# Earlier adaLN weight loads and a new unit order around the layer-1 pool mixer

A Trainium2 kernel in raw Bass, reviewed for correctness before it was run.

## The reference

~~~python
import jax, jax.numpy as jnp
from jax import lax
import numpy as np
D_MODEL = 1024
BATCH = 1
SEQ = 128
DEPTH = 2
DEC_BATCH = 1
DEC_SEQ = 512
PAST_LEN = 128
GRID_W = 64
N_MIXERS = 2
N_ATTN_LAYERS = (DEPTH + N_MIXERS - 1) // N_MIXERS
N_POOL_LAYERS = DEPTH // N_MIXERS
N_HEADS = 8
N_KV_HEADS = 2
HEAD_DIM = 128
GROUP = N_HEADS // N_KV_HEADS
QKV_DIM = (N_HEADS + 2 * N_KV_HEADS) * HEAD_DIM
ROPE_AXIS_DIM = HEAD_DIM // 2
ROPE_THETA = 10000.0
Q_BLOCK = 128
POOL_WINDOWS = (2, 4, 8, 16)
N_POOL_GROUPS = 4
POOL_GROUP_DIM = D_MODEL // N_POOL_GROUPS
PEER_HEADS = 8
PEER_N_KEYS = 128
PEER_N_EXPERTS = PEER_N_KEYS * PEER_N_KEYS
PEER_TOPK = 16
PEER_QUERY_DIM = 256
PEER_HALF = PEER_QUERY_DIM // 2
PEER_BLOCK = 128
EPS = 1e-6
kernel_name = "hybrid_dit_gqa_pool_peer_step"
def rmsnorm(x, g):
    xf = x.astype(jnp.float32)
    y = xf * lax.rsqrt(jnp.mean(xf * xf, axis=-1, keepdims=True) + EPS)
    return y.astype(x.dtype) * g
def adaln(cond, w, b):
    m = jax.nn.silu(cond) @ w + b
    return jnp.split(m, 6, axis=-1)
def modulate(x, g, shift, scale):
    return rmsnorm(x, g) * (1.0 + scale) + shift
def grid_rope_tables(n):
    rows = n // GRID_W
    row = jnp.repeat(jnp.arange(rows), GRID_W).astype(jnp.float32)
    col = jnp.tile(jnp.arange(GRID_W), rows).astype(jnp.float32)
    half = ROPE_AXIS_DIM // 2
    inv = jnp.power(ROPE_THETA, -jnp.arange(half, dtype=jnp.float32) / half)
    ar = row[:, None] * inv[None, :]
    ac = col[:, None] * inv[None, :]
    return (jnp.cos(ar), jnp.sin(ar), jnp.cos(ac), jnp.sin(ac))
def rotate(x, cos, sin):
    half = x.shape[-1] // 2
    cos = cos[:, None, :].astype(x.dtype)
    sin = sin[:, None, :].astype(x.dtype)
    x1, x2 = x[..., :half], x[..., half:]
    return jnp.concatenate([x1 * cos - x2 * sin, x1 * sin + x2 * cos], axis=-1)
def apply_rope2d(x, tables):
    cr, sr, cc, sc = tables
    return jnp.concatenate([rotate(x[..., :ROPE_AXIS_DIM], cr, sr),
                            rotate(x[..., ROPE_AXIS_DIM:], cc, sc)], axis=-1)
def qkv_proj(h, w_qkv, q_g, k_g):
    b, s, _ = h.shape
    qkv = h @ w_qkv
    nq = N_HEADS * HEAD_DIM
    nk = N_KV_HEADS * HEAD_DIM
    q = qkv[..., :nq].reshape(b, s, N_HEADS, HEAD_DIM)
    k = qkv[..., nq:nq + nk].reshape(b, s, N_KV_HEADS, HEAD_DIM)
    v = qkv[..., nq + nk:].reshape(b, s, N_KV_HEADS, HEAD_DIM)
    return rmsnorm(q, q_g), rmsnorm(k, k_g), v
def block_attention(q, k, v):
    b, s = q.shape[:2]
    nb = s // Q_BLOCK
    qb = q.reshape(b, nb, Q_BLOCK, N_KV_HEADS, GROUP, HEAD_DIM).transpose(1, 0, 2, 3, 4, 5)
    scale = HEAD_DIM ** -0.5
    def one(qi):
        sc = jnp.einsum('bqkgd,btkd->bkgqt', qi, k).astype(jnp.float32) * scale
        p = jax.nn.softmax(sc, axis=-1).astype(v.dtype)
        return jnp.einsum('bkgqt,btkd->bqkgd', p, v)
    o = lax.map(one, qb)
    return o.transpose(1, 0, 2, 3, 4, 5).reshape(b, s, N_HEADS * HEAD_DIM)
def pool_mixer(h, w, scale):
    b, s, _ = h.shape
    hf = h.astype(jnp.float32)
    t = jnp.arange(s)
    outs = []
    for j, win in enumerate(POOL_WINDOWS):
        xg = hf[..., j * POOL_GROUP_DIM:(j + 1) * POOL_GROUP_DIM]
        cs = jnp.concatenate([jnp.zeros((b, 1, POOL_GROUP_DIM), jnp.float32), jnp.cumsum(xg, axis=1)], axis=1)
        lo = jnp.clip(t - win // 2, 0, s)
        hi = jnp.clip(t + win // 2, 0, s)
        mean = (cs[:, hi] - cs[:, lo]) / (hi - lo).astype(jnp.float32)[None, :, None]
        outs.append((mean - xg).astype(h.dtype) @ w[j])
    return jnp.concatenate(outs, axis=-1) * scale
def peer(h, wq, keys, u, v):
    b, s, d = h.shape
    x = h.reshape(-1, d)
    t = x.shape[0]
    q = (x @ wq).reshape(t, PEER_HEADS, 2, PEER_HALF)
    sc = jnp.einsum('thpc,hpnc->thpn', q, keys).astype(jnp.float32)
    s_top, i_top = lax.top_k(sc, PEER_TOPK)
    cand = (s_top[:, :, 0, :, None] + s_top[:, :, 1, None, :]).reshape(t, PEER_HEADS, PEER_TOPK * PEER_TOPK)
    cs, ci = lax.top_k(cand, PEER_TOPK)
    i1 = jnp.take_along_axis(i_top[:, :, 0], ci // PEER_TOPK, axis=-1)
    i2 = jnp.take_along_axis(i_top[:, :, 1], ci % PEER_TOPK, axis=-1)
    idx = i1 * PEER_N_KEYS + i2
    g = jax.nn.softmax(cs, axis=-1).astype(h.dtype)
    nb = t // PEER_BLOCK
    xb = x.reshape(nb, PEER_BLOCK, d)
    ib = idx.reshape(nb, PEER_BLOCK, PEER_HEADS, PEER_TOPK)
    gb = g.reshape(nb, PEER_BLOCK, PEER_HEADS, PEER_TOPK)
    def one(args):
        xi, ii, gi = args
        a = jnp.einsum('thkd,td->thk', u[ii], xi)
        act = jax.nn.gelu(a, approximate=False) * gi
        return jnp.einsum('thk,thkd->td', act, v[ii])
    out = lax.map(one, (xb, ib, gb))
    return out.reshape(b, s, d)
def setup_inputs(seed: int = 0) -> dict:
    key = jax.random.key(seed)
    ks = jax.random.split(key, 24)
    f32 = jnp.float32
    nrm = lambda k, shp: jax.random.normal(k, shp, f32)
    return {
        "x_prompt": nrm(ks[0], (BATCH, SEQ, D_MODEL)),
        "x_sample": nrm(ks[1], (DEC_BATCH, DEC_SEQ, D_MODEL)),
        "cache_k": nrm(ks[2], (DEC_BATCH, N_ATTN_LAYERS, PAST_LEN, N_KV_HEADS, HEAD_DIM)),
        "cache_v": nrm(ks[3], (DEC_BATCH, N_ATTN_LAYERS, PAST_LEN, N_KV_HEADS, HEAD_DIM)),
        "c": nrm(ks[4], (DEC_BATCH, D_MODEL)),
        "c_ctx": nrm(ks[5], (D_MODEL,)),
        "ada_w": nrm(ks[6], (DEPTH, D_MODEL, 6 * D_MODEL)) * (0.5 * D_MODEL ** -0.5),
        "ada_b": nrm(ks[7], (DEPTH, 6 * D_MODEL)) * 0.02,
        "norm_mix_g": 1.0 + 0.1 * nrm(ks[8], (DEPTH, D_MODEL)),
        "norm_ffn_g": 1.0 + 0.1 * nrm(ks[9], (DEPTH, D_MODEL)),
        "final_norm_g": 1.0 + 0.1 * nrm(ks[10], (D_MODEL,)),
        "attn_w_qkv": nrm(ks[11], (N_ATTN_LAYERS, D_MODEL, QKV_DIM)) * D_MODEL ** -0.5,
        "attn_q_norm_g": 1.0 + 0.1 * nrm(ks[12], (N_ATTN_LAYERS, HEAD_DIM)),
        "attn_k_norm_g": 1.0 + 0.1 * nrm(ks[13], (N_ATTN_LAYERS, HEAD_DIM)),
        "attn_w_o": nrm(ks[14], (N_ATTN_LAYERS, N_HEADS * HEAD_DIM, D_MODEL)) * (N_HEADS * HEAD_DIM) ** -0.5,
        "pool_w": nrm(ks[15], (N_POOL_LAYERS, N_POOL_GROUPS, POOL_GROUP_DIM, POOL_GROUP_DIM)) * POOL_GROUP_DIM ** -0.5,
        "pool_scale": 1.0 + 0.1 * nrm(ks[16], (N_POOL_LAYERS, D_MODEL)),
        "peer_wq": nrm(ks[17], (DEPTH, D_MODEL, PEER_HEADS * PEER_QUERY_DIM)) * D_MODEL ** -0.5,
        "peer_keys": nrm(ks[18], (DEPTH, PEER_HEADS, 2, PEER_N_KEYS, PEER_HALF)) * PEER_HALF ** -0.5,
        "peer_u": nrm(ks[19], (DEPTH, PEER_N_EXPERTS, D_MODEL)) * D_MODEL ** -0.5,
        "peer_v": nrm(ks[20], (DEPTH, PEER_N_EXPERTS, D_MODEL)),
    }
def reference(x_prompt, x_sample, cache_k, cache_v, c, c_ctx, ada_w, ada_b, norm_mix_g, norm_ffn_g,
              final_norm_g, attn_w_qkv, attn_q_norm_g, attn_k_norm_g, attn_w_o, pool_w, pool_scale,
              peer_wq, peer_keys, peer_u, peer_v):
    x = x_prompt
    new_k_list = []
    new_v_list = []
    for i in range(DEPTH):
        sh1, sc1, g1, sh2, sc2, g2 = adaln(c_ctx, ada_w[i], ada_b[i])
        h = modulate(x, norm_mix_g[i], sh1, sc1)
        j = i // N_MIXERS
        if i % N_MIXERS == 0:
            q, k, v = qkv_proj(h, attn_w_qkv[j], attn_q_norm_g[j], attn_k_norm_g[j])
            new_k_list.append(k)
            new_v_list.append(v)
            mix = block_attention(q, k, v) @ attn_w_o[j]
        else:
            mix = pool_mixer(h, pool_w[j], pool_scale[j])
        x = x + g1 * mix
        h = modulate(x, norm_ffn_g[i], sh2, sc2)
        x = x + g2 * peer(h, peer_wq[i], peer_keys[i], peer_u[i], peer_v[i])
    y_prompt = rmsnorm(x, final_norm_g)
    new_k = jnp.stack(new_k_list, axis=1)
    new_v = jnp.stack(new_v_list, axis=1)
    x = x_sample
    tables = grid_rope_tables(x_sample.shape[1])
    for i in range(DEPTH):
        sh1, sc1, g1, sh2, sc2, g2 = [m[:, None, :] for m in adaln(c, ada_w[i], ada_b[i])]
        h = modulate(x, norm_mix_g[i], sh1, sc1)
        j = i // N_MIXERS
        if i % N_MIXERS == 0:
            q, k, v = qkv_proj(h, attn_w_qkv[j], attn_q_norm_g[j], attn_k_norm_g[j])
            q = apply_rope2d(q, tables)
            k = apply_rope2d(k, tables)
            k_all = jnp.concatenate([cache_k[:, j], k], axis=1)
            v_all = jnp.concatenate([cache_v[:, j], v], axis=1)
            mix = block_attention(q, k_all, v_all) @ attn_w_o[j]
        else:
            mix = pool_mixer(h, pool_w[j], pool_scale[j])
        x = x + g1 * mix
        h = modulate(x, norm_ffn_g[i], sh2, sc2)
        x = x + g2 * peer(h, peer_wq[i], peer_keys[i], peer_u[i], peer_v[i])
    y_sample = rmsnorm(x, final_norm_g)
    return (y_prompt, y_sample, new_k, new_v)
_drawn_inputs = setup_inputs
def setup_inputs(seed=0):
    import zlib
    import numpy as np
    out = dict(_drawn_inputs(seed))
    spreads = {}
    factors = {'attn_q_norm_g': 2.679}
    for name, (base, spread) in spreads.items():
        noise = np.random.default_rng([zlib.crc32(name.encode()), seed]).standard_normal(out[name].shape)
        drawn = base * np.exp(spread * noise) if base else spread * noise
        out[name] = __import__('jax').numpy.asarray(drawn.astype(out[name].dtype))
    for name, factor in factors.items():
        out[name] = (out[name] * factor).astype(out[name].dtype)
    return out
~~~

## The kernel before

This version passed the check below.

Parts that the change does not touch are left out, as marked.

~~~python
from contextlib import ExitStack
import numpy as np
import concourse.bass as bass
from concourse import mybir
ALU = mybir.AluOpType
ACT = mybir.ActivationFunctionType
AX = mybir.AxisListType
F32 = mybir.dt.float32
U32 = mybir.dt.uint32
U16 = mybir.dt.uint16
F16 = mybir.dt.float16
P = 128
D = 1024
K = D // P
DEPTH = 2
TS, TP = 512, 128
T = TS + TP
TILES = T // P
SEGS = ((0, TS), (TS, T))
NH, NKV, HD = 8, 2, 128
KT = (P + TS) // P
SCALE = HD ** -0.5
EPS = 1e-6
WINDOWS = (2, 4, 8, 16)
PH, NKEY, TOPK = 8, 128, 16
HP = 2 * PH
BLOCKS = ((0, 1, 16), (1, 2, 8), (3, 4, 4), (7, 9, 2))
CANDS = sum(n * w for _, n, w in BLOCKS)
NCAND = CANDS - 1
NE = NKEY * NKEY
CH = 512
NADA = 6 * D // CH
NMIX = 2 * D // CH
PAD = 8
PW = PAD + TS + 2 * PAD + TP + PAD
PSEG = ((PAD, PAD + TS), (3 * PAD + TS, 3 * PAD + T))
LOWEST = -3.0e38
GT = 2
DT = TILES - GT
TD = DT * P
NG = GT * P
RING = 8
GROUP = 8
GROUPS = NKEY // GROUP
ITERS = GROUPS // 2
ROWS = NG // ITERS
PER = ROWS // GROUP
PAIRS = NKEY // 2
XCUT = 4
XK = K // XCUT
TB = 64
HOT = 8
SLOTS = 3
HALF = PH // 2
TH = T // 2
QG = NH // 2
UNITS = 2 * TILES
CHUNKS = 4 * TILES
SCR = 3
NSLOT = P // HOT
ALL_SLOTS = DT * NSLOT
FIRST_HOT = 3
PER_UNIT = 8
LAG = 4
AHEAD = 2
HH = HOT // 2
ACT_RESTS = 4
PACE = 7
GSCALE = float(2 ** 14)
F32R = mybir.dt.float32r
O_C = 0
O_B = O_C + 2 * K
O_G = O_B + DEPTH * 6 * K
O_H = O_G + 5 * K
O_PS = O_H + 2
N_SMALL = O_PS + K
C_ID, C_ONE, C_ROT, C_IO, C_SEL = 0, P, 2 * P, 3 * P, 4 * P
C_TH = C_SEL + 2
C_RT = C_TH + TOPK
N_RT = sum(w - 1 for w in WINDOWS)
N_CONST = C_RT + N_RT
CG = 4
CW = P // CG
ADA_FIRST = [(0, j) for j in range(NMIX)]
ADA_MID = [(0, j) for j in range(NMIX, 5 * D // CH)]
ADA_LATER = ([(0, j) for j in range(5 * D // CH, NADA)] + [(1, j) for j in range(3 * D // CH)],
             [(1, j) for j in range(5 * D // CH, NADA)])
EARLY = [("ada",) + a for a in ADA_FIRST[2:]]
ADA_POOL = [(1, j) for j in range(3 * D // CH, 5 * D // CH)]
def order_of_units():
    def norm(i):
        return [(("norm", i), "A"), (("ntok", i), "A"), (("nrow", i), "A")]
    def ada(some, i):
        return ([(("ada",) + some[i], "A")] if i < len(some) else []) + ([(("adat",) + some[i - 1], "A")] if i else [])
    first = lambda kind, j: ((kind,) + ADA_FIRST[j], "M")
    o = [first("ada", 0), first("ada", 1), first("adat", 0), (("norm", 0), "A"), first("ada", 2), (("ntok", 0), "A"),
         first("adat", 1), first("ada", 3), (("nrow", 0), "N"), first("adat", 2), first("adat", 3)]
    o += [(("proj", NH), "A"), (("proj", NH + 1), "A"), (("hsum", NH), "A"), (("v", 0), "A"), (("hsum", NH + 1), "A")]
    o += [(("v", t), "A") for t in range(1, TILES)]
    for h in range(NH):
        o.append((("proj", h), "A"))
        if h == QG:
            o.append((("qsum", 0), "M"))
        if h == QG + 1:
            o.append((("qtok", 0), "M"))
        o += [(("rot", NH + i), "D") for i in range(NKV)] if h == 0 else [(("rot", h - 1), "D")]
    o += [(("qsum", 1), "M"), (("rot", NH - 1), "D"), (("qtok", 1), "M")]
    n_att = NH * TILES
    for n in range(n_att + 3):
        if n < n_att:
            o.append((("score", n), "A"))
        if n % TILES == 4 and n // TILES < len(ADA_MID):
            o.append((("ada",) + ADA_MID[n // TILES], "M"))
        if n and n % TILES == 0 and n // TILES <= len(ADA_MID):
            o.append((("adat",) + ADA_MID[n // TILES - 1], "M"))
        if n >= 3 and (n - 3) % TILES == TILES - 1:
            o.append((("pv", (n - 3) // TILES), "M"))
        if 2 <= n < n_att + 2:
            o.append((("pt", n - 2), "T"))
    o += [(("wo", m), "D") for m in range(K)]
    for L in range(DEPTH):
        if L:
            o += norm(2)
            for i in range(len(ADA_POOL) + 1):
                o += [(("pool", m), "D") for m in range(2 * i, min(2 * i + 2, K))] + ada(ADA_POOL, i)
        o += norm(2 * L + 1)
        o += [(("experts", L), "X")]
        o += [(("ob", L, m), "D") for m in range(K)]
    o += norm(4)
    return o
def chunk_at(t, p):
    return p if t % 2 == 0 else 3 - p
def place_of(t, j):
    return chunk_at(t, j)
def half_at(t, p):
    return p if t % 2 == 0 else 1 - p
def route_order(L):
    late = [("ada",) + a for a in ADA_LATER[L]]
    done = []
    def next_ada():
        if len(done) >= len(late):
            return []
        unit = late[len(done)]
        done.append(unit)
        return [unit] + ([("adat",) + done[-2][1:]] if len(done) > 1 else [])
    o = []
    for u in range(-1, UNITS):
        for r in range(PER_UNIT):
            c, part = 2 * u + 2 + r // 4, r % 4
            if c < CHUNKS:
                o.append(("wq", L, c // 4, chunk_at(c // 4, c % 4), part))
                if c and part < 2:
                    o.append((("turn", "score")[part], L, c - 1))
            elif c == CHUNKS and part < 2:
                o.append((("turn", "score")[part], L, c - 1))
            if u % 2 == 0 and u >= 2 and r == 3:
                o.append(("exp", L, u // 2 - 1))
            if u % 2 and 3 <= u < 2 * DT + 3 and r == 0:
                o.append(("picks", L, (u - 3) // 2))
            q = PER_UNIT * (u - FIRST_HOT) + r
            if 0 <= q - LAG < ALL_SLOTS:
                g = q - LAG
                o.append(("gates", L, g))
                if g % (NSLOT // 2) == NSLOT // 2 - 1:
                    o.append(("store", L, g // NSLOT, g // (NSLOT // 2) % 2))
            if 0 <= q - AHEAD < ALL_SLOTS:
                o.append(("rest", L, q - AHEAD))
            if L == 0 and 4 <= u < UNITS - 1 and r == PER_UNIT - 1 or u == UNITS - 1 and r % 2:
                o += next_ada()
    while len(done) < len(late):
        o += next_ada()
    return o + [("adat",) + late[-1][1:], ("htok", L)]
def build(nc, ins, outs):
    xT_d, small_d, const_d, trig_d, ck_d, cv_d, ada_d, qkv_d, wo_d, pw_d, wq_d, keys_d, u_d, v_d, uT_d, vP_d = ins
    y_d, nk_d, nv_d = outs
    ORDER = order_of_units()
    A, Dn, Tn, Mn, Nn = {}, {}, {}, {}, {}
    BEFORE, R, R_END = {}, {}, {}
    for name, cls in ORDER:
        if cls == "X":
            BEFORE[name[1]] = len(A)
            for unit in route_order(name[1]):
                if unit[0] in ("ada", "adat"):
                    R[unit] = len(R)
                if unit[0] == "wq" and unit[4] == 3:
                    R[unit[0:4]] = len(R)
            R_END[name[1]] = len(R)
            continue
        table = {"A": A, "D": Dn, "T": Tn, "M": Mn, "N": Nn}[cls]
        table[name] = len(table)
    chunks = [(("ada",) + a, ("ada",) + a) for a in ADA_FIRST[:2]]
    chunks += [(("qkv", 2), ("v", TILES - 1)), (("qkv", 0), ("proj", 3)), (("qkv", 1), ("proj", 7))]
    chunks += [(("ada",) + a, ("ada",) + a) for a in ADA_MID]
    chunks += [(("wo", 0), ("wo", 3)), (("wo", 1), ("wo", 7))]
    LAST_LOAD, SHARED = {}, {}
    for L in range(DEPTH):
        if L:
            chunks += [(("pool",), ("pool", K - 1)), (("ada",) + ADA_POOL[-1], ("ada",) + ADA_POOL[-1])]
        held = None
        for unit in route_order(L):
# ... lines 201 to 205 left out
            elif unit[0] == "wq":
                chunks.append((unit[0:4], unit[0:4]))
                held = unit[3]
            elif unit[0] == "ada":
                chunks.append((unit, unit))
                held = None
        LAST_LOAD[len(chunks) - 1] = L
    CN = {c[0]: n for n, c in enumerate(chunks)}
    for unit, first_use in SHARED.items():
        CN[unit] = CN[first_use]
    QUERY = [c[0] for c in chunks if c[0][0] == "wq"]
    USE = {c[0]: c[1] for c in chunks}
    HALVES = {}
# ... lines 219 to 223 left out
    SECOND = {}
    for L in range(DEPTH):
        for unit in route_order(L):
            if unit[0] == "wq" and unit[4] == 1:
                SECOND[unit[0:4]] = len(SECOND) + 1
    with ExitStack() as ctx:
        def sb(name, shape, dt=F32, where=None):
            return (where or ctx).enter_context(nc.sbuf_tensor(name, shape, dt))
        def sem(name):
            return ctx.enter_context(nc.semaphore(name))
        bankA = [ctx.enter_context(nc.psum_tensor(f"bankA{i}", [P, 1024], F32)) for i in range(2)]
        bankD = [ctx.enter_context(nc.psum_tensor(f"bankD{i}", [P, 1024], F32)) for i in range(2)]
        gates_d = nc.dram_tensor("gates_scratch", [TD // TB, P, NKEY, TB], F32).ap()
# ... lines 237 to 259 left out
        with ExitStack() as front:
            std = sb("std", [P, T], where=front)
            keys = sb("keys", [P, HP, NKEY], where=front)
            adar = sb("adar", [P, 2, CH], where=front)
            wch = sb("wch", [P, 2, K * CH], where=front)
# ... lines 265 to 284 left out
            QT, OT = qT[:, 0:NH, :], qT[:, NH:2 * NH, :]
# ... lines 286 to 294 left out
            PT = sq[:, :, :].rearrange("p k t -> p (k t)").rearrange("p (b j q) -> p b j q", b=2, j=KT)
            with ExitStack() as rt:
                gbuf = sb("gbuf", [P, 2, NKEY, TB], where=rt)
                hot = sb("hot", [P, SLOTS, HOT, 2, P], F16, where=rt)
                parts = sb("parts", [P, SLOTS, 2, HOT, P], F16, where=rt)
                mask = sb("mask", [P, 2, HALF, TOPK, TOPK], F16, where=rt)
                against = sb("against", [P, 2, TOPK * TOPK], F16, where=rt)
                ci16 = sb("ci16", [P, HALF * TOPK], U16, where=rt)
                sc = sb("sc", [P, SCR, 4, NKEY], where=rt)
                sc2 = sb("sc2", [P, 8, NKEY], where=rt)
                cand = sb("cand", [P, HALF, CANDS], where=rt)
                top = sb("top", [P, 2, HALF, TOPK], where=rt)
# ... lines 307 to 316 left out
            with ExitStack() as pl:
                pads = sb("pads", [P, K, PW], where=pl)
                win2 = sb("win2", [P, 2, 2, PW], where=pl)
                adap = sb("adap", [P, len(ADA_POOL) - 1, K * CH], where=pl)
            with ExitStack() as dn:
                uraw = sb("uraw", [P, 2, 2 * D], where=dn)
# ... lines 323 to 338 left out
        num16 = actg[:, :].bitcast(F16).rearrange("p (t j two) -> p t j two", j=2, two=2)
        early_buf = [qT[:, :, :].rearrange("p h t -> p (h t)")[:, i * K * CH:(i + 1) * K * CH] for i in range(len(EARLY))]
        wflat = wch[:, :, :].rearrange("p b n -> p (b n)")
        ngp = TD // TB * 4 * TB
# ... lines 343 to 366 left out
        chunk_ready = [sem(f"chunk_ready{i}") for i in range(2)]
        early_ready = [sem(f"early_ready{i}") for i in range(len(EARLY))]
        adap_ready = [sem(f"adap_ready{i}") for i in range(len(ADA_POOL) - 1)]
        row_ready = [sem(f"row_ready{i}") for i in range(RING)]
        a_full = sem("a_full")
# ... lines 372 to 430 left out
        vl_ready = sem("vl_ready")
        a_done = sem("a_done")
        gelu_ready = sem("gelu_ready")
        wm_ready = sem("wm_ready")
# ... lines 435 to 454 left out
        NSPLIT = NH + NKV + 2
        QFIRST = NKV + 2
# ... lines 457 to 481 left out
        def _(sp):
            def source(name):
                if name[0] == "ada":
                    return ada_d[name[1], name[2]]
                if name[0] == "qkv":
# ... lines 487 to 496 left out
                sp.dma_start(vraw[:, slot, :], vP_d[L, bass.ds(p, 1)].rearrange("o p n -> (o p) n")
                             ).then_inc(vraw_ready[slot], 16)
            def load_gates(e, slot):
                sp.dma_start(wflat[:, slot * ngp:(slot + 1) * ngp].rearrange("p (b n) -> p b n", n=4 * TB),
                             gates_d[:, :, bass.ds(e, 4), :].rearrange("b p i t -> p b (i t)")
                             ).then_inc(gp_ready[slot], 16)
            def expert_loads(L):
                def group(g, last=False):
                    for p in range(GROUP // 2):
                        q = g * GROUP + (2 * p + L * NKEY)
                        if not (last and p >= 2):
                            sp.wait_ge(ul_ready, q + (2 + 2))
                            load_u(L, g * (GROUP // 2) + (p + 2), p % 2)
                            sp.wait_ge(vl_ready, q + (2 + 2))
                            load_v(L, g * (GROUP // 2) + (p + 2), p % 2)
                        if p % 2 and not last:
                            sp.wait_ge(wm_ready, q + (2 + 4))
                            load_gates(g * GROUP + (2 * p + 6), p // 2)
                sp.wait_ge(stored[0], 16 * ((L + 1) * DT + 1))
                for p in range(2):
                    load_u(L, p, p)
                for p in range(2):
                    load_v(L, p, p)
                sp.wait_ge(stored[1], 16 * ((L + 1) * DT + 1))
                sp.wait_ge(r_full, R_END[L])
                load_gates(0, 0)
                load_gates(4, 1)
                with sp.Fori(0, GROUPS - 1) as g:
                    group(g)
                group(GROUPS - 1, last=True)
            for i in range(2):
                sp.sem_inc(stored[i], 16)
            sp.dma_start(small[:, :], small_d).then_inc(small_ready, 16)
            for n, (name, last) in enumerate(chunks):
                if name[0] == "wq" and chunks[n - 2][0][0] == "wq":
                    sp.wait_ge(q_half, SECOND[chunks[n - 2][1]])
                    sp.dma_start(wch[:, n % 2, 0:K * CH // 2], source(name)[:, 0:K * CH // 2]).then_inc(half_ready[n % 2], 16)
                if n >= 2 and name != ("pool",):
                    u = chunks[n - 2][1]
                    if u in A:
                        sp.wait_ge(a_full, A[u] + 1)
                    elif u in R:
                        sp.wait_ge(r_full, R[u] + 1)
                    elif u in Mn:
                        sp.wait_ge(m_full, Mn[u] + 1)
                    else:
                        sp.wait_ge(d_full, Dn[u] + 1)
                src = source(name)
                if name[0] == "wq":
                    if chunks[n - 2][0][0] != "wq":
                        sp.dma_start(wch[:, n % 2, 0:K * CH // 2], src[:, 0:K * CH // 2]).then_inc(half_ready[n % 2], 16)
                    sp.dma_start(wch[:, n % 2, K * CH // 2:K * CH], src[:, K * CH // 2:K * CH]).then_inc(chunk_ready[n % 2], 16)
                else:
                    sp.dma_start(wch[:, n % 2, 0:src.shape[1]], src).then_inc(chunk_ready[n % 2], 16)
                if n == 1:
                    sp.dma_start(const[:, :], const_d).then_inc(const_ready, 16)
                    for i in range(XCUT):
                        sp.dma_start(xT[:, i * XK:(i + 1) * XK, :], xT_d[:, i * XK:(i + 1) * XK, :]).then_inc(x_ready[i], 16)
                    for i, unit in enumerate(EARLY):
                        sp.dma_start(early_buf[i], source(unit)).then_inc(early_ready[i], 16)
                if name == ("qkv", 0):
                    sp.dma_start(trig[:, :, :], trig_d).then_inc(att_in, 16)
                    sp.dma_start(kA[:, :, 0:P], ck_d).then_inc(att_in, 16)
                    sp.dma_start(vA[:, 0, :], cv_d).then_inc(att_in, 16)
                    sp.dma_start(keys[:, :, :], keys_d[0]).then_inc(keys_ready, 16)
                if name == ("wo", 1):
                    sp.wait_ge(rope_done, NH + NKV)
                    sp.dma_start(nk_d, kP[:, :, :]).then_inc(out_done, 16)
                    sp.wait_ge(a_free, A[("v", TILES - 1)] + 1)
                    sp.dma_start(nv_d, vP[:, :]).then_inc(out_done, 16)
                if name == ("pool",):
                    for i, unit in enumerate(ADA_POOL[:-1]):
                        sp.dma_start(adap[:, i, :], source(("ada",) + unit)).then_inc(adap_ready[i], 16)
                if n in LAST_LOAD:
                    L = LAST_LOAD[n]
                    expert_loads(L)
                    if L == 0:
                        sp.wait_ge(d_full, Dn[("ob", 0, K - 1)] + 1)
                        sp.dma_start(keys[:, :, :], keys_d[1]).then_inc(keys_ready, 16)
            for k in range(K):
                sp.wait_ge(y_ready, k + 1)
                sp.dma_start(y_d[:, k, :], hT[:, k, :]).then_inc(out_done, 16)
            sp.wait_ge(out_done, (2 + K) * 16)
        @block.gpsimd
        def _(pool):
            for u in range(QFIRST):
                pool.wait_ge(whi_ready, u + 1)
                hi, lo = split_parts(u)
                pool.tensor_tensor(lo, split_source(u), hi.bitcast(F32), ALU.subtract).then_inc(wlo_first, 1)
            for L in range(DEPTH):
                if L == 1:
                    pool.wait_ge(d_full, Dn[("ob", 0, K - 1)] + 1)
                    pool.memset(pads[:, :, 0:PAD], 0.0)
                    pool.memset(pads[:, :, PAD + TS:3 * PAD + TS], 0.0)
                    pool.memset(pads[:, :, PW - PAD:PW], 0.0).then_inc(pads_zeroed, 1)
                m3 = mask[:, :, :, :, :].rearrange("p c t a k -> p (c t) (a k)")
                def weigh(s, c):
                    v = L * UNITS + s
                    if c == 0:
                        pool.wait_ge(mask_ready, v + 1)
                    last = pool.tensor_tensor(
                        mask[:, c, :, :, :], mask[:, c, :, :, :],
                        topf[:, c, :, :].unsqueeze(3).to_broadcast([P, HALF, TOPK, TOPK]), ALU.mult)
                    if c:
                        last.then_inc(mask_scaled, 1)
                def fold_eight(s):
                    pool.wait_ge(mask_scaled, L * UNITS + s + 1)
                    pool.tensor_tensor(m3[:, :, 0:8 * TOPK], m3[:, :, 0:8 * TOPK], m3[:, :, 8 * TOPK:16 * TOPK], ALU.add
                                       ).then_inc(mask_folded, 1)
                def fold_rest(s):
                    n = L * (UNITS - 1) + s
                    pool.wait_ge(mask_folded, n * 2 + 1)
                    pool.tensor_tensor(m3[:, :, 0:4 * TOPK], m3[:, :, 0:4 * TOPK], m3[:, :, 4 * TOPK:8 * TOPK], ALU.add
                                       ).then_inc(mask_folded, 1)
                    pool.wait_ge(mask_folded, n * 2 + 2)
                    pool.tensor_tensor(m3[:, :, 0:2 * TOPK], m3[:, :, 0:2 * TOPK], m3[:, :, 2 * TOPK:4 * TOPK], ALU.add
                                       ).then_inc(mask_halved, 1)
                    pool.wait_ge(mask_halved, n + 1)
                    t, hf = s // 2, half_at(s // 2, s % 2)
                    for c in range(2):
                        last = pool.tensor_tensor(
                            i12[:, t % 2, c, hf * HALF * TOPK:(hf + 1) * HALF * TOPK].rearrange("p (t k) -> p t k", k=TOPK),
                            mask[:, c, :, 0, :], mask[:, c, :, 1, :], ALU.add)
                    last.then_inc(mask_done, 1)
                def high_part(g):
                    G, t = L * ALL_SLOTS + g, g // NSLOT
                    t0 = g % NSLOT * HOT
                    pool.wait_ge(hot_ready, G + 1)
                    pool.tensor_tensor(
                        parts[:, G % SLOTS, 0, :, :], hot[:, G % SLOTS, :, 0, :],
                        high[:, t % 2, t0:t0 + HOT].unsqueeze(2).to_broadcast([P, HOT, P]), ALU.mult).then_inc(high_ready, 1)
                def gather(table, slot, g):
                    pool.indirect_dma_start(
                        out=row_buf[slot], out_offset=None, in_=table.rearrange("l e d -> (l e) d"),
                        in_offset=bass.IndirectOffsetOnAxis(ap=idxc[:, g % 2, slot:slot + 1], axis=0),
                    ).then_inc(row_ready[slot], 16)
                def gather_ring(table, i, it, g):
                    pool.wait_ge(rows_free, it * ROWS + (g * RING + 1))
                    rows_of = bass.ds(i * ROWS + g * RING, RING) if not isinstance(i, int) else slice(
                        i * ROWS + g * RING, i * ROWS + (g + 1) * RING)
                    pool.tensor_copy(idxc[:, g % 2, :], idx[:, rows_of]).then_inc(idx_copied, 1)
                    pool.wait_ge(idx_copied, it * (ROWS // RING) + (g + 1))
                    pool.sem_inc(pool_passed, 1)
                    for j in range(RING):
                        pool.wait_ge(rows_free, it * ROWS + (g * RING + j + 1))
                        pool.sem_inc(pool_passed, 1)
                        gather(table, j, g)
                for u in range(UNITS):
# ... lines 645 to 668 left out
        def _(act):
# ... lines 670 to 676 left out
            def keep_scores(u):
                if u >= SCR:
                    act.wait_ge(sc_used, u - SCR + 1)
                act.wait_ge(sc_full, u + 1)
                act.copy(sc[:, u % SCR, :, :], scored[u // CHUNKS].rearrange("p (c n) -> p c n", n=NKEY)).then_inc(sc_copied, 1)
            def exponent(L, t):
                act.wait_ge(gexp_in, L * TILES + t + 1)
# ... lines 684 to 692 left out
            def keep_gates(L, g):
# ... lines 694 to 696 left out
                for b in range(2):
                    n = g % (NSLOT // 2) * HOT + b * HH
                    act.wait_ge(g_full, G * 2 + b + 1)
                    act.activation(gbuf[:, half, :, n:n + HH],
                                   bankD[1][:, b * 512:(b + 1) * 512].rearrange("p (t i) -> p i t", i=NKEY),
                                   ACT.Copy, scale=1.0 / GSCALE).then_inc(g_out, 1)
            def store_gates(L, t, half):
# ... lines 704 to 706 left out
            def route(L):
                for name in route_order(L):
# ... lines 709 to 723 left out
                    elif kind == "gates":
                        keep_gates(L, name[2])
                    elif kind == "ada":
                        n = R[name]
                        act.wait_ge(r_full, n + 1)
# ... lines 729 to 742 left out
            def experts(L):
                def split_u(q, b, c, n):
                    act.wait_ge(a_done, q + 1)
                    act.sem_inc(act_passed, 1)
                    act.wait_ge(uraw_ready[b], n * 16 + 16)
                    act.copy(uh[:, c, :], uraw[:, b, c * D:(c + 1) * D]).then_inc(uh_ready, 1)
                def group(g, last=False):
                    for c in range(GROUP):
                        q = g * GROUP + (c + L * NKEY)
                        n = g * (GROUP // 4) + (c // 4 + L * (PAIRS // 2))
                        b = c // 2 % 2
                        act.wait_ge(wl_ready, q + 1)
                        act.sem_inc(act_passed, 1)
                        act.wait_ge(a_done, q + 3)
                        act.activation(wt[:, c % 2, :], abank[c % 2], ACT.Gelu).then_inc(gelu_ready, 1)
                        act.wait_ge(v_done, q + 1)
# ... lines 759 to 766 left out
                for c in range(2):
                    split_u(L * NKEY + c, 0, c, L * (PAIRS // 2))
                act.wait_ge(dense_begun, L + 1)
                with act.Fori(0, ITERS) as g:
# ... lines 771 to 775 left out
                group(GROUPS - 1, last=True)
                act.wait_ge(v_done, (L + 1) * NKEY + 2)
                act.copy(ytok[:, 0, :], ybank[0][:, :]).then_inc(yt_act, 1)
                act.copy(ytok[:, 2, :], ybank[2][:, :]).then_inc(yt_act, 1)
# ... lines 780 to 783 left out
            def shift(i):
                L, half = divmod(i, 2)
                for k in range(K):
                    act.wait_ge(scaled, i * K + k + 1)
                    dst = [hhi[:, k, a:b] for a, b in SEGS] if i == 0 else [pads[:, k, q0:q1] if i == 2 else hT[:, k, a:b] for (a, b), (q0, q1) in zip(SEGS, PSEG)]
                    for c, (a, b) in enumerate(SEGS):
                        last = act.activation(dst[c], hT[:, k, a:b], ACT.Identity,
                                              bias=mod[:, L, 3 * half, k, c:c + 1])
# ... lines 792 to 795 left out
            for name, cls in ORDER:
# ... lines 797 to 832 left out
                free = m_free if cls == "M" else a_free
                if kind == "ada":
                    act.copy(adar[:, name[2] % 2, :], bank[:, 0:CH]).then_inc(free, 1)
                elif kind == "adat":
# ... lines 837 to 896 left out
        def _(v):
# ... lines 898 to 925 left out
            def norm(i):
# ... lines 927 to 940 left out
                for k in range(K):
                    for c, (a, b) in enumerate(((0, T),) if i == 4 else SEGS):
                        gain = small[:, O_G + 4 * K + k:O_G + 4 * K + k + 1] if i == 4 else amod[:, L, n, k, c:c + 1]
                        last = v.scalar_tensor_tensor(out=hT[:, k, a:b], in0=xT[:, k, a:b], scalar=gain,
                                                      in1=row[:, a:b], op0=ALU.mult, op1=ALU.mult)
                    last.then_inc(y_ready if i == 4 else scaled, 1)
                if i == 0:
                    for k in range(K):
                        v.wait_ge(h_ready, k + 1)
                        for c, (a, b) in enumerate(SEGS):
                            last = v.scalar_tensor_tensor(out=hlo[:, k, a:b], in0=hT[:, k, a:b],
                                                          scalar=mod[:, 0, 0, k, c:c + 1], in1=hhi[:, k, a:b].bitcast(F32),
# ... lines 953 to 1054 left out
            def pooling():
                v.wait_ge(pads_zeroed, 1)
                edge = C_RT
                for j, win in enumerate(WINDOWS):
                    half = win // 2
                    v.wait_ge(h_ready, 2 * K + 2 * j + 2)
# ... lines 1061 to 1076 left out
                    edge += win - 1
                    for c, (a, b) in enumerate(SEGS):
                        q0, q1 = PSEG[c]
                        last = v.scalar_tensor_tensor(out=sq[:, 2 * j:2 * j + 2, a:b], in0=cur[:, :, q0 - half:q1 - half],
# ... lines 1081 to 1088 left out
            def routing(L):
                by_tile = lambda x: x[:, :].rearrange("p (s t) -> p t s", t=GT)
                heads = lambda x: x.rearrange("p (h k) -> p h k", k=TOPK)
                def search(t, p):
# ... lines 1093 to 1211 left out
                    if L and t >= DT:
                        v.tensor_scalar(base, topi[:, 0, :, 0:1], float(L * NKEY), None, ALU.add)
                    else:
                        v.tensor_tensor(base, topi[:, 0, :, 0:1], heads(zeros)[:, :, 0:1], ALU.add)
# ... lines 1216 to 1231 left out
                def row_numbers(t):
                    i1, i2 = i12[:, t % 2, 0, :], i12[:, t % 2, 1, :]
                    v.wait_ge(mask_done, L * UNITS + 2 * t + 2)
                    v.scalar_tensor_tensor(out=by_tile(idx)[:, t - DT, :], in0=i1, scalar=float(NKEY), in1=i2,
                                           op0=ALU.mult, op1=ALU.add).then_inc(idx_ready, 1)
                def gate_numbers(t):
# ... lines 1238 to 1251 left out
                def one_hots(g):
                    G = L * ALL_SLOTS + g
# ... lines 1254 to 1280 left out
                v.memset(zeros, 0.0)
                for c, rows in enumerate((first_of, iota[:, 0:TOPK])):
                    v.tensor_copy(against[:, c, :].rearrange("p (a k) -> p a k", k=TOPK),
                                  rows.unsqueeze(2).to_broadcast([P, TOPK, TOPK]))
# ... lines 1285 to 1304 left out
            def experts(L):
# ... lines 1306 to 1321 left out
                def group(g, row, last=False):
                    for c in range(GROUP):
                        q = g * GROUP + (c + L * NKEY)
                        b = c // 2 % 2
                        v.wait_ge(gelu_ready, q + 3)
# ... lines 1327 to 1343 left out
                for c in range(2):
                    split_u(L * NKEY + c, 0, c)
                v.wait_ge(htok_ready, (L + 1) * GT)
                with v.Fori(0, ITERS) as g:
# ... lines 1348 to 1372 left out
                if L == 0:
                    modulation(1, 0, 3, (0,))
                v.wait_ge(v_done, (L + 1) * NKEY + 2)
                v.tensor_copy(ytok[:, 1, :], ybank[1][:, :]).then_inc(yt_dve, 1)
                v.wait_ge(rows_free, RING + (L + 1) * 2 * NG)
# ... lines 1378 to 1402 left out
        def _(pe):
            def chunk(name, cols=CH):
                if name[1:] in ADA_POOL[:-1]:
                    i = ADA_POOL.index(name[1:])
                    pe.wait_ge(adap_ready[i], 16)
                    return adap[:, i, :].rearrange("p (k n) -> p k n", n=cols)
                if name in EARLY:
                    i = EARLY.index(name)
# ... lines 1411 to 1421 left out
            def turn(u):
                L = u // CHUNKS
# ... lines 1424 to 1429 left out
            def score(u):
                L = u // CHUNKS
# ... lines 1432 to 1440 left out
            def gates(L, g):
                G = L * ALL_SLOTS + g
# ... lines 1443 to 1464 left out
            def route(L):
                for name in route_order(L):
                    kind = name[0]
                    if kind in ("ada", "adat"):
                        n = R[name]
                        bank = ring[L][n % 2]
# ... lines 1471 to 1497 left out
                    elif kind == "gates":
                        gates(L, name[2])
                    elif kind == "ada":
                        w = chunk(name)
                        for k in range(K):
# ... lines 1503 to 1506 left out
                    elif kind == "adat":
                        pe.wait_ge(r_free, R[("ada",) + name[1:]] + 1)
                        for m in range(CH // P):
                            last = pe.matmul(bank[:, 2 * m:2 * m + 2], adar[:, name[2] % 2, m * P:(m + 1) * P], fold,
# ... lines 1511 to 1520 left out
            def experts(L):
                def scan(q, c):
                    pe.wait_ge(gelu_ready, q + 1)
                    pe.wait_ge(ul_ready, q + 3)
                    for k in range(K):
# ... lines 1526 to 1528 left out
                        last = pe.matmul(abank[c], lo, hh[:, k, :], start=False, stop=k == K - 1)
                    last.then_inc(a_done, 1)
                def spread(q, c, first, final):
                    pe.wait_ge(vl_ready, q + 3)
# ... lines 1533 to 1541 left out
                def group(g, first=False, last=False):
                    for c in range(GROUP):
                        q = g * GROUP + (c + L * NKEY)
                        if not (last and c == GROUP - 1):
                            scan(q + 1, (c + 1) % 2)
# ... lines 1547 to 1552 left out
                pe.wait_ge(r_free, R_END[L])
                scan(L * NKEY, 0)
                group(0, first=True)
                with pe.Fori(1, GROUPS - 1) as g:
# ... lines 1557 to 1585 left out
            def low_part(c, bank):
# ... lines 1587 to 1593 left out
                return last
            pe.sem_inc(a_done, 2)
            pe.sem_inc(v_done, 2)
            for name, cls in ORDER:
# ... lines 1598 to 1611 left out
                if cls in ("A", "D") and n >= 2:
                    pe.wait_ge(a_free if cls == "A" else d_free, n - 1)
                if kind == "ada":
                    L, j = name[1:]
                    if j == 0 and L == 0:
# ... lines 1617 to 1622 left out
                elif kind == "adat":
                    if cls == "M":
                        pe.wait_ge(m_free, Mn[("ada",) + name[1:]] + 1)
                    else:
                        pe.wait_ge(a_free, A[("ada",) + name[1:]] + 1)
                    pe.wait_ge(const_ready, 16)
                    for m in range(CH // P):
# ... lines 1630 to 1758 left out
def shape_constants():
# ... lines 1760 to 1771 left out
    const[:, C_TH:C_TH + TOPK] = [sum(n * w for _, n, w in BLOCKS[:b]) + i * BLOCKS[b][2]
                                  for b in range(len(BLOCKS)) for i in range(BLOCKS[b][1])]
    grid = 64
    f = np.power(np.float32(10000.0), -np.arange(quarter, dtype=np.float32) / np.float32(quarter)).astype(np.float32)
# ... lines 1776 to 1787 left out
def kernel(x_prompt, x_sample, cache_k, cache_v, c, c_ctx, ada_w, ada_b, norm_mix_g, norm_ffn_g,
# ... lines 1789 to 1805 left out
    cv = np.ascontiguousarray(arr["cache_v"][0, 0]).reshape(P, NKV * HD)
    ada = np.stack([rows(w, CH) for w in arr["ada_w"]])
    qkv = rows(arr["attn_w_qkv"][0], CH)
    wo = rows(arr["attn_w_o"][0], CH)
    pw = np.ascontiguousarray(arr["pool_w"][0].reshape(4, 2, P, 256).transpose(2, 0, 1, 3)).reshape(P, 2048)
    wq = np.stack([rows(w, CH) for w in arr["peer_wq"]])
    keys = np.ascontiguousarray(arr["peer_keys"].reshape(DEPTH, HP, NKEY, P).transpose(0, 3, 1, 2))
    uT = np.ascontiguousarray(arr["peer_u"].reshape(DEPTH, PAIRS, 2, P, K, P).transpose(0, 1, 5, 2, 4, 3)
                              ).reshape(DEPTH, PAIRS, P, 2 * D)
    vP = np.ascontiguousarray(arr["peer_v"].reshape(DEPTH, PAIRS, 2, P, D).transpose(0, 1, 3, 2, 4)
                              ).reshape(DEPTH, PAIRS, P, 2 * D)
    ins = dict(xT=xT, small=small, const=const, trig=trig, ck=ck, cv=cv, ada=ada, qkv=qkv, wo=wo, pw=pw,
               wq=wq, keys=keys, u=arr["peer_u"], v=arr["peer_v"], uT=uT, vP=vP)
    outs = dict(yT=(P, K, T), nk=(P, NKV, P), nv=(P, NKV * HD))
    nc = _bacc.Bacc("TRN2", target_bir_lowering=False, num_devices=1)
    in_aps = [nc.dram_tensor("in_" + n, a.shape, F32, kind="ExternalInput").ap() for n, a in ins.items()]
    out_aps = [nc.dram_tensor("out_" + n, s, F32, kind="ExternalOutput").ap() for n, s in outs.items()]
# ... lines 1823 to 1829 left out
~~~

## The change

Beside the layer-1 pool mixer the kernel computes four adaLN column blocks, three of which sit in a dedicated buffer, `adap`. This version issues those three loads when the dense expert scans of layer 0 are done, so the transfers run behind the end of the expert phase and the output units. The unit order now starts the adaLN products before the first pool product. The tensor engine then has work while the vector engine forms the window sums, and the last transposed adaLN unit ends before the last pool pair.

~~~diff
--- before.py
+++ after.py
@@ -120,10 +120,11 @@
     o += [(("wo", m), "D") for m in range(K)]
     for L in range(DEPTH):
         if L:
             o += norm(2)
-            for i in range(len(ADA_POOL) + 1):
-                o += [(("pool", m), "D") for m in range(2 * i, min(2 * i + 2, K))] + ada(ADA_POOL, i)
+            o += ada(ADA_POOL, 0) + ada(ADA_POOL, 1)
+            for i in range(2, len(ADA_POOL) + 2):
+                o += [(("pool", m), "D") for m in range(2 * i - 4, 2 * i - 2)] + (ada(ADA_POOL, i) if i <= len(ADA_POOL) else [])
         o += norm(2 * L + 1)
         o += [(("experts", L), "X")]
         o += [(("ob", L, m), "D") for m in range(K)]
     o += norm(4)
@@ -563,15 +564,15 @@
                     sp.wait_ge(rope_done, NH + NKV)
                     sp.dma_start(nk_d, kP[:, :, :]).then_inc(out_done, 16)
                     sp.wait_ge(a_free, A[("v", TILES - 1)] + 1)
                     sp.dma_start(nv_d, vP[:, :]).then_inc(out_done, 16)
-                if name == ("pool",):
-                    for i, unit in enumerate(ADA_POOL[:-1]):
-                        sp.dma_start(adap[:, i, :], source(("ada",) + unit)).then_inc(adap_ready[i], 16)
                 if n in LAST_LOAD:
                     L = LAST_LOAD[n]
                     expert_loads(L)
                     if L == 0:
+                        sp.wait_ge(a_done, NKEY + 2)
+                        for i, unit in enumerate(ADA_POOL[:-1]):
+                            sp.dma_start(adap[:, i, :], source(("ada",) + unit)).then_inc(adap_ready[i], 16)
                         sp.wait_ge(d_full, Dn[("ob", 0, K - 1)] + 1)
                         sp.dma_start(keys[:, :, :], keys_d[1]).then_inc(keys_ready, 16)
             for k in range(K):
                 sp.wait_ge(y_ready, k + 1)
~~~

## The check

The check is the build for the chip, then a run in the instruction-level simulator with its race detector on. The run must end, and the outputs must be finite and agree with the reference within bounds. The ways it can end:

A. it passes
B. a data race: two accesses to the same memory (SBUF, PSUM or DRAM) that nothing orders, a PSUM bank conflict among them
C. a semaphore race: a wait that different increments can meet, or an increment or clear that is not ordered with a wait and can change what the wait sees
D. deadlock or hang: instructions wait on each other for ever, whether the build finds the cycle, the simulator stops, or the run times out
E. NaN or inf turns up in an output or on the way
F. wrong values: finite, but they differ from the reference by more than the check allows
G. a read of memory that was never written or still holds another tile's data, or an access out of bounds
H. the build refuses the kernel: no space, an operand or instruction that the hardware rules do not allow, or a check of the builder such as low-precision accumulation
I. the chip stops the program with an error

## The review, before the run

**Unit order.** `ADA_POOL` is (1,6) to (1,9).
- Old order: p0 p1 ada0 p2 p3 ada1 adat0 p4 p5 ada2 adat1 p6 p7 ada3 adat2 adat3.
- New order: ada0 ada1 adat0 p0 p1 ada2 adat1 p2 p3 ada3 adat2 p4 p5 adat3 p6 p7.
- At i=5 the guard `if i <= len(ADA_POOL)` avoids `some[4]`. All eight pool units appear once.

Within class A the sequence is unchanged, and so is the sequence within class D. Bank parity, `a_free`/`d_free` counts and alternation of the two `adar` halves therefore stay as they were. ada2 overwrites the half that adat0 read, and PE order places adat0 first. Only the interleave of A and D moves. Safe.

**Deadlock.** ada0 now precedes p0 and needs only `adap_ready[0]`. ACT evacuates both `ada` and `adat`, so pool evacuation does not block the A ring. `a_done` starts at 2 (`pe.sem_inc(a_done, 2)`) and each scan adds 1, so `NKEY + 2` = 130 is the last scan of layer 0. SP has already issued every expert load by then. The wait is met, and the later `d_full` wait needs nothing from SP. No cycle found.

**Chunk ring.** The `("pool",)` chunk skips its own wait, but SP has still waited for `("ob", 0, K-1)` before it. The (1,9) chunk and the following `wq` chunks see the same uses as before.

**Semaphores.** Each `adap_ready[i]` gets 16 once. `a_done` has one producer and no clear. Safe.

**End of `adap` life.** Routing of layer 1 reuses the bytes only after norm(3). That needs adat3, hence every PE read of `adap`. Safe.

**Start of `adap` life: least trusted.** `rt`, `pl` and `dn` are sibling scopes and share bytes.
- `pads` takes 8·672·4 = 21504 B and `win2` takes 10752 B. `adap` therefore covers bytes 32256 to 81408 of the region, 49152 B.
- The `rt` buffers there are finished: SP waited for both `stored` semaphores and for `R_END[0]`.
- The `dn` buffers are not all finished. The old code loaded `adap` after `d_full` for `("ob", 0, K-1)`, which covered all of them. The new wait covers what the scans consume, but not all the `dn` buffers.

After scan 127, much remains:
- In `group`, ACT waits `a_done, q + 3`, which for q=127 is exactly 130, and only then writes `wt`.
- It next waits `v_done, q + 1`, which appears to gate the split of v for that chunk. That split reads `vraw` and writes the v operand slots.
- PE still has spread 126 and spread 127 to run.
- SP's last check on the v side is `vl_ready` ≥ 126, with the starting offset of 2 that the waits imply. Splits 124 to 127 are not covered by that check.

Nothing orders the last of these accesses before the new DMAs.

Could `adap` lie only over scan-side memory? `uraw` is at offset 0 and ends at 16384, below `adap`. The remaining scan buffers are `uh` and its low part (16384 B) and `hh` with its low part (about 24576 B). That is 40960 B, less than the 49152 B of `adap`. The rest would have to be unallocated or otherwise dead.

The natural order makes it concrete. If `vraw` follows `uraw`, it spans 16384 to 32768. Its last 512 B, in slot 1, fall inside `adap`. Pair 63, which holds q=126 and q=127, uses that slot. The v operand slots would follow within the range. The declarations after `uraw` are not shown, so this is an inference, but the sizes argue strongly for overlap. A wait on `v_done` plus the consumers, or the old `d_full` wait, would close it.

**Numerics, shapes.** Sources, slices and `adap` indices are unchanged.

Chances: A 0.22, B 0.68, C 0.02, D 0.03, E 0.01, F 0.02, G 0.01, H 0.01, I 0.00.

Forecast: B

## The result

The version failed with a data race.

~~~text
RaceCondition: Single-core race (core 0)
WRITE(adap) without proper synchronization with prior op WRITE(vraw) that updates vraw_ready1 to 512, but this WRITE only waited on vraw_ready1 >= 496. Both are SDMA packets (numbered per (queue, engine) ring, over the whole run, in the order their producers registered them): prior is packets on HWDGE queue of SP (qSPDynamicHW) engines 0,1,2,3,4,5,6,7,8,9,10,11,12,13,14,15 (#230 on engine 0); current is packets on HWDGE queue of SP (qSPDynamicHW) engines 0,1,2,3,4,5,6,7,8,9,10,11,12,13,14,15 (#231 on engine 0): same ring (engine 0), but no packet from #230 up to (not including) #231 carries DM [cut]
Prior Instruction I-265 :  SP DMACopy wait:S[vl_ready]>=126 out=[dt.float32@vraw_set+2048:[[4096, 128], [1, 2048]]] in=[dt.float32@in_vP_set+16515072:[[2048, 128], [1, 2048]]] queue=qSPDynamicHW mode=Copy oob_is_err=True cce_op=AluOpType.bypass single_packet=False ant_dge_precooked=True  update:S[vraw_ready1]+=16
Current Instruction I-267 :  SP DMACopy wait:S[a_done]>=130 out=[dt.float32@adap_set:[[12288, 128], [1, 4096]]] in=[dt.float32@in_ada_set+9437184:[[4096, 128], [1, 4096]]] queue=qSPDynamicHW mode=Copy oob_is_err=True cce_op=AluOpType.bypass single_packet=False ant_dge_precooked=True  update:S[adap_ready0]+=16
~~~

## The repair

A later version passed the same check. Against the failing version:

~~~diff
--- before.py
+++ after.py
@@ -563,18 +563,19 @@
                 if name == ("wo", 1):
                     sp.wait_ge(rope_done, NH + NKV)
                     sp.dma_start(nk_d, kP[:, :, :]).then_inc(out_done, 16)
                     sp.wait_ge(a_free, A[("v", TILES - 1)] + 1)
                     sp.dma_start(nv_d, vP[:, :]).then_inc(out_done, 16)
                 if n in LAST_LOAD:
                     L = LAST_LOAD[n]
                     expert_loads(L)
                     if L == 0:
+                        sp.wait_ge(vl_ready, NKEY + 2)
                         sp.wait_ge(a_done, NKEY + 2)
                         for i, unit in enumerate(ADA_POOL[:-1]):
                             sp.dma_start(adap[:, i, :], source(("ada",) + unit)).then_inc(adap_ready[i], 16)
                         sp.wait_ge(d_full, Dn[("ob", 0, K - 1)] + 1)
                         sp.dma_start(keys[:, :, :], keys_d[1]).then_inc(keys_ready, 16)
             for k in range(K):
                 sp.wait_ge(y_ready, k + 1)
                 sp.dma_start(y_d[:, k, :], hT[:, k, :]).then_inc(out_done, 16)
             sp.wait_ge(out_done, (2 + K) * 16)
~~~

## Why

The fault is the move of the three `adap` loads to a point where the last load into `vraw` may still be in flight. `adap` belongs to the scope `pl`. The declaration of `vraw` is left out of the printed code (`uraw` is in the sibling scope `dn`), but the tool's message shows that `adap` and `vraw` share bytes.

**The prior write.** It is I-265, with `out=[dt.float32@vraw_set+2048` and a source offset of 16515072.
- One pair holds 128·2048 = 262144 elements, so the offset is pair 63, the last pair of layer 0. An element offset of 2048 is slot 1.
- SP issues this load in `group(GROUPS - 1, last=True)` with g = 15 and p = 1. There q = 15·8 + 2 = 122, and `sp.wait_ge(vl_ready, q + (2 + 2))` gives the printed 126.
- Slot 1 takes the odd pairs, 32 of them in layer 0, so this load brings `vraw_ready1` to 32·16 = 512.

**What SP knew.** `pe.wait_ge(vl_ready, q + 3)` implies a starting value of 2, so `vl_ready` ≥ 126 means that splits 0 to 123 are done. Split 123 consumed pair 61, the 31st load of slot 1, and 31·16 = 496. That is the tool's "only waited on vraw_ready1 >= 496".

**The current write.** It is I-267, the first `adap` load. Its source offset 9437184 is 18·524288, which is `ada_d[1, 6]`. The only new wait before it is `sp.wait_ge(a_done, NKEY + 2)`. `a_done` counts scans on the u side, and at 130 it does not imply that `vraw_ready1` has reached 512. The two transfers are neighbours on one ring, #230 and #231, and ring order does not order their writes.

**Why the old place was safe.** There the loads came with the `("pool",)` chunk. SP reached that chunk after `sp.wait_ge(d_full, Dn[("ob", 0, K - 1)] + 1)`, that is, after the expert phase and its output units.

**The repair.** The one line that matters is `sp.wait_ge(vl_ready, NKEY + 2)`. At 130 all 128 splits of layer 0 are done, 127 included. The last split had to wait for pair 63 to land, so the write to `vraw` is complete. Its bytes have also been read, so splits 126 and 127 can no longer read overwritten data. `load_v` already relies on the same semaphore for reuse of a slot. This is a real ordering and not a silenced check.

The repair changes nothing else, and the passing run cleared the rest. The new unit order of `pool` and `ada` has nothing to do with the fault. `a_done` ≥ 130 stays; whether it is still needed was not run.

**Not settled.** The message gives no byte addresses. The overlap of 512 B (32256 to 32768) worked out in the review fits the report, but assumes that `vraw` follows `uraw`. The tool stopped at the first conflict, so it did not report the reads by the late splits on their own.

## On a chip

It could do harm on a chip. The Trainium skill's page "DMA: Bandwidth & Descriptors" says that two DMAs on the same engine and queue may finish their writes in either order, so expert rows of pair 63 could land on the adaLN weights, or the weights could replace rows that a split has yet to read. That the bytes overlap rests on the tool message; how often the transfers would collide is not shown.

## The review in hindsight

The review chose the right letter and the right place. The deciding step compared what SP's last check on the v side covers with who still uses the shared bytes: "SP's last check on the v side is `vl_ready` ≥ 126" and "Splits 124 to 127 are not covered". It also named slot 1 of pair 63, which the tool confirms.

One detail was off. "The v operand slots would follow within the range" does not fit the repaired version. That version does not wait for spreads 126 and 127, which read those slots, before it issues the `adap` loads, and it still passed. So those slots very probably lie outside `adap`. The suggested cure, a wait on `v_done` plus the consumers or the old `d_full` wait, was sound but broader than needed: the repaired version passed with `vl_ready` at 130 beside the `a_done` wait.

The review also spoke of the split that reads `vraw`, while the tool first objected to the load that fills it. Its note that "SP has already issued every expert load by then" held the clue, because issued does not mean landed. The reported pair was SP's own last load and its next one.

## What to carry to other kernels

When a DMA is moved earlier into memory that another phase shares, list every buffer of that phase that overlaps it, with the last write and the last read of each. For each one, check that the new wait implies both; a counter on one operand stream need not cover the last accesses of another stream. The writes of two DMAs from one queue are not ordered by being issued in turn, so check that the last prefetch of a loop has landed and that its consumer has finished reading it. The consumer's semaphore at its final count shows both only if the consumer waited for the load, directly or through another engine's signal, and signals after its last read.
